# A change to a kernel

A Trainium2 kernel in raw Bass. Each change is traced through the code before it is run; then its result is given, and at the end why.

## The inputs

From the reference program:

~~~python
D_MODEL = 1024
BATCH = 1
SEQ = 256
DEPTH = 1
GLA_HEADS = 4
GLA_DK = 128
GLA_DV = 256
GLA_RANK = 16
GLA_TAU = 16.0
GLA_CHUNK = 64
MOBA_HEADS = 8
MOBA_DH = 64
MOBA_BLOCK = 256
MOBA_TOPK = 3
MOBA_Q_CHUNK = 16
REL_BUCKETS = 32
REL_MAX_DIST = 128
D_FF = 2816
CONV_W = 3
EPS = 1e-6
N_BRANCHES = 2
NEG_INF = -1e30
GLA_QK_W = GLA_HEADS * GLA_DK
GLA_V_W = GLA_HEADS * GLA_DV
MOBA_W = MOBA_HEADS * MOBA_DH
IN_SPLITS = (GLA_QK_W, GLA_QK_W, GLA_V_W, GLA_V_W, GLA_RANK, MOBA_W, MOBA_W, MOBA_W, N_BRANCHES * D_MODEL)
D_IN = 2 * GLA_QK_W + 2 * GLA_V_W + GLA_RANK + 3 * MOBA_W + N_BRANCHES * D_MODEL
D_MIX = D_MODEL
SB_HEADS = 8
SB_HEAD_DIM = 64
SB_WIDTH = SB_HEADS * SB_HEAD_DIM
POOL_WINDOWS = (2, 4, 8, 16)
POOL_GROUPS = len(POOL_WINDOWS)
POOL_WIDTH = D_MIX - SB_WIDTH
POOL_GROUP_DIM = POOL_WIDTH // POOL_GROUPS
IN_PROJ_COLS = 3 * SB_WIDTH + POOL_WIDTH
Q_BLOCK = 128
N_MEM = 256
MEM_HEADS = 4
MEM_HEAD_DIM = D_MODEL // MEM_HEADS
N_EXPERTS = 32
TOP_K = 4
def setup_inputs(seed=0):
    out = dict(first_inputs(seed))
    for name, value in second_inputs(seed + 1).items():
        if name != "x":
            out[name + "_2"] = value
    for name, value in third_inputs(seed + 2).items():
        if name != "x":
            out[name + "_3"] = value
    return out
def setup_inputs(seed=0):
    import zlib
    import numpy as np
    out = dict(_drawn_inputs(seed))
    spreads = {}
    factors = {'g_mem_q_2': 3.033,
     'b_expert_in_2': 5.637,
     'b_expert_out_2': 5.234,
     'l0_ffn1_norm_3': 3.948,
     'l0_a_q_norm_3': 8.0,
     'l0_a_k_norm_3': 8.0,
     'l0_idx_k_norm_3': 4.017,
     'l0_b_q_norm_3': 6.838,
     'l0_b_k_norm_3': 7.09,
     'l0_b_lq1_3': 3.402,
     'l0_b_lk1_3': 4.471,
     'l0_b_subln_3': 5.632,
     'l0_mem_norm_3': 8.0,
     'l0_mem_src_norm_3': 8.0,
     'l0_mem_q_norm_3': 8.0,
     'l0_mem_k_norm_3': 8.0,
     'l0_ffn2_norm_3': 7.668,
     'l1_ffn1_norm_3': 8.0,
     'l1_mix_norm_3': 8.0,
     'l1_c_q_norm_3': 8.0,
     'l1_c_k_norm_3': 8.0,
     'l1_c_rel_bias_3': 2.872,
     'l1_mem_norm_3': 8.0,
     'l1_mem_src_norm_3': 8.0,
     'l1_mem_q_norm_3': 8.0,
     'l1_mem_k_norm_3': 8.0,
     'l1_ffn2_norm_3': 28.255}
    for name, (base, spread) in spreads.items():
        noise = np.random.default_rng([zlib.crc32(name.encode()), seed]).standard_normal(out[name].shape)
        drawn = base * np.exp(spread * noise) if base else spread * noise
        out[name] = jnp.asarray(drawn.astype(out[name].dtype))
    for name, factor in factors.items():
        out[name] = (out[name] * factor).astype(out[name].dtype)
    return out
~~~

## The kernel

This version passes the check below. Parts that the changes do not touch are left out, as marked.

~~~python
import math
from contextlib import ExitStack
import numpy as np
import concourse.bass as bass
from concourse import mybir
F32 = mybir.dt.float32
ALU = mybir.AluOpType
ACT = mybir.ActivationFunctionType
AX_X = mybir.AxisListType.X
P = 128
T = 256
D = 1024
KT = D // P
CH = 4096
SLOTS = 5
# ... lines 16 to 19 left out
E = 32
# ... lines 21 to 23 left out
PAIRS = E // 2
PAIRS_FIRST = 12
# ... lines 26 to 54 left out
CONST, N_CONST = layout([("ident", P), ("ones", P), ("block64", P), ("cumsum", P), ("later", P),
                         ("mask64", 64), ("strict", T + P), ("pool_fix", 64), ("eps", 5), ("row32", 1),
                         ("number", 64), ("row", 1), ("upto", P), ("home", 1)])
# ... lines 58 to 64 left out
def constants():
# ... lines 66 to 77 left out
    first = np.arange(16)
    fix = [w / np.minimum(first + 1.0, w) for w in (2, 4, 8, 16)]
# ... lines 80 to 83 left out
    put("home", p // 2 * (6 * 2 * P) + p % 2)
# ... lines 85 to 191 left out
def build(nc, stream, small_d, const_d, onehot_d, x_d, mem2_d, mem3_d, b_down_d, tables_d, out_d):
    n_chunks = stream.shape[0]
    with ExitStack() as ctx:
        def sb(name, cols, parts=P):
            return ctx.enter_context(nc.sbuf_tensor(f"sb_{name}", [parts, cols], F32))
        WEIGHTS = sb("weights", SLOTS * CH + 2 * 1024 + KT * T)
# ... lines 198 to 202 left out
        A = sb("a", 8192)
# ... lines 204 to 209 left out
        def sem(name):
            if name not in sems:
                sems[name] = ctx.enter_context(nc.semaphore(name))
            return sems[name]
        banks = Banks([sem(f"bank{b}_filled") for b in range(8)], [sem(f"bank{b}_emptied") for b in range(8)])
        loaded = [sem(f"slot{s}_loaded") for s in range(SLOTS)]
# ... lines 216 to 224 left out
        def tiles(buf, n, first=0):
            return [tile(buf, first + i) for i in range(n)]
# ... lines 227 to 233 left out
        HOMES = [A[:, :], WEIGHTS[:, 2 * CH:4 * CH], WEIGHTS[:, 0:2 * CH], WEIGHTS[:, 4 * CH:6 * CH]]
        MOE_HOMES = len(HOMES)
        EXPERT_ROW = 2 * CH
        by_pairs = bass.AP(tensor=stream.tensor, offset=0, ap=[[P * EXPERT_ROW, 6 * E // 2], [EXPERT_ROW, P], [1, EXPERT_ROW]])
        by_experts = bass.AP(tensor=stream.tensor, offset=0, ap=[[CH, 6 * E * P - 2 * P + 2], [EXPERT_ROW, P], [1, CH]])
        MOE_FIRST = 35 + 14
        MOE_CHUNKS = 6
# ... lines 241 to 269 left out
        late(dict(full("n_mix2", X, lambda i: BOTH_GAINS[:, i:i + 1], H, eps_both),
                  first=dict(name="n_final", gain=gain_of("norm_final"), eps=eps6, then=1e-5)))
# ... lines 272 to 276 left out
        late(dict(full("l0_n1", X, lambda i: BOTH_GAINS[:, 8 + i:9 + i], H, eps_both),
                  first=dict(name="n_final2", gain=gain_of("g_final"), eps=eps5, then=1e-6)))
# ... lines 279 to 296 left out
        def half(buf, first, h, lo=0, n=T):
            t = (first + h // 2) * T + lo
# ... lines 299 to 332 left out
                   LOGA=SQ[:, 0:1024], T1=SQ[:, 1024:2048], ALR=O[0:33, 0:T], AT=TR[:, :])
        STATE = [None, R[:, 0:1024], R[:, 1024:2048], A[:, 5120:6144]]
        GATES = A[:, 4096:8192]
        def x_added(eng, name):
            for i in range(4):
                x_part_added(eng, name, i)
        def x_part_added(eng, name, i):
            if name in DOWNS:
                banks.wait_emptied(eng, (name, 4 if i < 2 else 3))
            else:
                banks.wait_emptied(eng, (name, i))
        SCALED = Q[:, 0:1024]
        STICK = T + P
        def stick(h, kind):
            at = (4 * (h % 2) + kind) * 512
            return A[:, at:at + STICK]
        POOLED, POOL_B = TR[:, 0:4 * T], EX[:, 0:4 * T]
        LOGIT, LOGIT_B, TOP4 = V[:, 2048:2120], [V[:, 2948 + 40 * t:2984 + 40 * t] for t in range(2)], V[:, 2128:2144]
        TOP_OF = [ST[:, 32 + 8 * t:40 + 8 * t] for t in range(2)]
        GATE_TOK, GATE_EXP, CHOSEN, PLACE = V[:, 2208:2272], V[:, 2272:2336], V[:, 2336:2400], V[:, 2400:2464]
        ROUTER_BIAS = V[:, 2468:2468 + E]
        TOP8, ZERO, IDX_W = ST[:, 32:40], ST[:, 56:58], ST[:, 40:56]
        H_TOK = R
        PAIR = 2 * LOT
        UPS = Q
        XG, HID = K[:, 0:KT * PAIR], K[:, KT * PAIR:2 * KT * PAIR]
        UPS_T = [V[:, 1024 * i:1024 * i + 512] for i in range(2)]
        SIG_T = [V[:, 1024 * i + 512:1024 * i + 768] for i in range(2)]
        Y_TOK, SPREAD = SQ[:, D:2 * D], SQ[:, 4 * PAIR:4 * PAIR + T]
        PICK, PICK_G = SQ[:, 0:2 * PAIR], SQ[:, 2 * PAIR:4 * PAIR]
        PAIR_CHUNKS = [(s, c) for c in range(MOE_CHUNKS) for s in range(2)]
        late_order = [2, 3, 0, 1, 4]
        loads_early = [sum(1 for c in range(MOE_FIRST) if c % PRE_SLOTS == s) if s < PRE_SLOTS else 0 for s in range(SLOTS)]
        PAIR_FILLS = [4, 3, 3, 3]
        GATHERED = [(3, 0), (2, 0)]
        MULTIPLIED = [(0, 0), (1, 0), (3, 1), (1, 1)]
        TURNED = [(2, 1), (0, 1), (3, 2), (0, 2)]
        RESULT = [(2, 2), (1, 2)]
        GATES_TURNED = (0, 3)
        class Lots:
            def __init__(self, tag, filled, emptied, base, loaded, transfers, freed):
                self.tag, self.filled, self.emptied, self.base = tag, filled, emptied, base
                self.loaded, self.transfers, self.freed = loaded, transfers, freed
            def sem(self, name):
                return sem(f"{self.tag}_{name}")
            def fill(self, i, bank, k):
                return i * PAIR_FILLS[bank] + (self.base[bank] + k)
            def wait_filled(self, eng, i, fill):
                eng.wait_ge(self.filled[fill[0]], self.fill(i, *fill) + 1)
            def wait_emptied(self, eng, i, fill):
# ... lines 383 to 388 stand in the diff
        MORE, MORE_OFF, MORE_POS = V[0:E, 2464:2496], V[:, 2496:2512], V[:, 2512:2516]
        MORE_OH, MORE_W, MORE_E = V[0:E, 2816:2864], V[0:E, 2864:2880], V[0:E, 2880:2896]
        MORE_HOME = V[0:E, 2896:2912]
        def index_head(pair, j):
            return 4 * (pair // 2) + pair % 2 + 2 * j
        SCORE, LEFT, LAM = A[:, 6144:6656], A[:, 6656:7168], R[:, 5 * T:5 * T + 128]
        COMBINED = [(Q[:, 0:1024], Q[:, 1024:2048], K[:, 0:1024]), (K[:, 1024:2048], O[:, 0:1024], O[:, 1024:2048])]
        TOKEN_SUMS, KEPT = [V[:, i * 512:(i + 1) * 512] for i in range(4)], [V[:, (8 + i) * T:(9 + i) * T] for i in range(4)]
        PROJECTED = {"b1": [("ka", 0), ("va", 0), ("va", 1), ("qb", 0), ("kb", 0), ("vb", 0), ("ra", 0), ("ra", 1)],
                     "b2": [("u2", 0), ("k2", 0), ("v2", 0)]}
        BY_TOKEN = {"va": lambda t: V[:, t * 1536:t * 1536 + 1024], "vb": lambda t: V[:, t * 1536 + 1024:(t + 1) * 1536],
                    "v2": lambda t: V[:, 2048 + t * 512:2560 + t * 512]}
        BY_FEATURE = {"ka": (K, None), "qb": (Q[:, 4 * T:], 0.125), "kb": (K[:, 4 * T:], None), "ra": (R, None),
                      "u2": (R, None), "k2": (R[:, 4 * T:], None)}
        for l in ("l0", "l1"):
            PROJECTED[l] = [(f"{l}_q", 1), (f"{l}_k", 0), (f"{l}_k", 1), (f"{l}_v", 0), (f"{l}_v", 1)]
            BY_TOKEN[f"{l}_v"] = lambda t: V[:, t * 1024:(t + 1) * 1024]
            BY_FEATURE[f"{l}_q"], BY_FEATURE[f"{l}_k"] = (Q, None), (K, None)
        four = [O[:, 0:1024], O[:, 1024:2048], V[:, 2048:3072], EX[:, :]]
        spare = [W[PRE_SLOTS][:, i * 1024:(i + 1) * 1024] for i in range(4)]
        FOUR_SPARE = {"b1": spare, "b2": spare, "l0": four, "l1": four}
        SUMS_AT = {"b1": W[PRE_SLOTS + 1][:, 0:2048], "b2": W[PRE_SLOTS + 1][:, 0:2048], "l0": A[:, 6144:8192], "l1": R[:, 0:2048]}
        kept_early = [W[PRE_SLOTS + 1][:, 2048 + i * T:2048 + (i + 1) * T] for i in range(4)]
        kept_late = [TR[:, i * T:(i + 1) * T] for i in range(4)]
        PROJECT_KEPT = {"b1": kept_early, "b2": kept_early, "l0": kept_late, "l1": kept_late}
        BY_LOG = ("n_pool", "n_sb", "l0_nq", "l0_nk", "l1_nq", "l1_nk")
        SCALED_BEFORE, n_scaled = {}, 0
        for l in ("b1", "b2", "l0", "l1"):
            for name, c in PROJECTED[l]:
                if name in BY_FEATURE:
                    SCALED_BEFORE.setdefault(name, n_scaled)
                    n_scaled += 2
        def units_scaled(eng, name, n):
            eng.wait_ge(sem("units_scaled"), SCALED_BEFORE[name] + n)
        def project_buffers(l, i):
            return [FOUR_SPARE[l][(3 * i + j) % 4] for j in range(3)]
        BY_SEVEN = FT // 2
        seven_at, seven_number, combined_number = {}, {}, {}
        DOWN_TILES = [range(4 * c, 4 * c + 4) for c in range(4)] + [range(16, 18), range(18, 22)]
        DOWNS = ["w_down", "l0_ffn1_down", "l0_ffn2_down", "l1_ffn1_down", "l1_ffn2_down"]
        DOWN_BANK = {1: 4, 5: 5, 2: 6, 6: 7, 4: 3, 3: 1, 7: 2}
        ACT_SUMS = [R[:, i * 1024:(i + 1) * 1024] for i in range(2)]
        PARTIAL = [V[:, 2048:2560], V[:, 2560:3072]]
        block = ctx.enter_context(nc.Block())
        @block.tensor
        def _(pe):
            chunk = [0]
            pending = [0]
            ring = [0]
            norm_count, squares_count = [0], [0]
# ... lines 439 to 447 left out
            def next_chunk():
                c = chunk[0]
                chunk[0] += 1
                moe_end = MOE_FIRST + MOE_CHUNKS * E
# ... lines 452 to 458 left out
                else:
                    pe.wait_ge(loaded[slot], 16 * (nth + 1))
# ... lines 461 to 468 left out
            def fm(name, src, chunks, pairs=False, norm=None, between={}):
                for c in range(chunks):
                    w = next_chunk()
                    for u in range(2):
                        b = ring_bank((name, 2 * c + u))
                        for m in range(2):
                            col = m * 256 + u * P if pairs else (2 * u + m) * P
                            for k in range(KT):
                                if norm and c == u == m == 0 and k % 2 == 0:
                                    norm_part(pe, norm, k // 2)
                                if name == "qa" and c == u == m == 0 and k == 4:
                                    pe.wait_ge(loaded[0], 16)
# ... lines 481 to 603 left out
            def first_sums(name):
                b = ring_bank((NORMS[name]["first"]["name"], 0))
# ... lines 606 to 793 left out
            def down_seven(name, ready):
                for c, tiles_ in enumerate(DOWN_TILES):
# ... lines 796 to 798 left out
                    half_n, first, last = len(tiles_) // 2, c == 0, c == len(DOWN_TILES) - 1
# ... lines 800 to 815 left out
                    for n in (1, 2, 6, 7, 4, 5, 3) if last else (1, 2, 5, 6, 4, 3, 7):
                        b = banks.begin(pe, (name, n), DOWN_BANK[n]) if first else DOWN_BANK[n]
# ... lines 818 to 821 left out
                        for m in range(4):
                            for k in range(half_n):
                                ins = mm(PS[b][:, m * P:(m + 1) * P], weights(k, m), moving(k), first and m == k == 0,
# ... lines 825 to 831 left out
            def swiglu(l, nth):
# ... lines 833 to 835 left out
                for c in range(1, BY_SEVEN):
                    seven_products(name, c)
                    if c == 1 and "first" in NORMS[f"{l}_n{nth}"]:
# ... lines 839 to 1094 left out
            b = ring_bank("router_bias")
            for half_ in range(2):
                ins = mm(PS[b][:, half_ * 16:half_ * 16 + 16], ones[0:1, :], S("b_router", half_ * 16, half_ * 16 + 16)[0:1, :],
                         True, True)
            ins.then_inc(banks.filled[b], 1)
            norm_done(pe, "n_moe")
            b = ring_bank("router")
            for t in range(2):
                for k in range(KT):
                    ins = mm(PS[b][:, t * E:(t + 1) * E], h[k][:, t * P:(t + 1) * P], S("w_router", k * E, (k + 1) * E),
                             k == 0, k == KT - 1)
                if t == 0:
                    late_sums("n_moe")
            ins.then_inc(banks.filled[b], 1)
            def turned_tokens(t):
                for u in range(2):
                    b = ring_bank(("h_tok", t, u))
                    for q in range(4):
                        ins = pe.transpose(PS[b][:, q * P:(q + 1) * P], h[4 * u + q][:, t * P:(t + 1) * P], ident)
                    ins.then_inc(banks.filled[b], 1)
            turned_tokens(0)
            pe.wait_ge(sem("chosen"), 2)
            b = ring_bank("places")
            mm(PS[b][:, 0:E], C("upto"), CHOSEN[:, 0:E], True, True)
            for col, first in ((E, C("upto")), (2 * E, ones)):
                mm(PS[b][:, col:col + E], ones, CHOSEN[:, 0:E], True, False)
                ins = mm(PS[b][:, col:col + E], first, CHOSEN[:, E:2 * E], False, True)
            ins.then_inc(banks.filled[b], 1)
            turned_tokens(1)
            for i in range(4):
                b = banks.begin(pe, ("moe", i), 4 + i)
                mm(PS[b][:, 0:1], ones, ZERO[:, 0:1], True, False, True)
            pe.wait_ge(sem("gates_ready"), 2)
            b = ring_bank("gates_turned")
            for t in range(2):
                ins = pe.transpose(PS[b][0:E, t * P:(t + 1) * P], GATE_TOK[:, t * E:(t + 1) * E], ident)
            ins.then_inc(banks.filled[b], 1)
            banks.wait_emptied(pe, "gates_turned")
            pe.wait_ge(sem("b_down_loaded"), 16)
            assert chunk[0] == MOE_FIRST and not pending[0]
            first_lots.base[:] = banks.fills[0:4]
            for t in range(2):
                for u in range(2):
                    banks.wait_emptied(pe, ("h_tok", t, u))
            def spread(last=False):
                for m in range(KT):
                    ins = pe.matmul(PS[4 + m // 2][:, (m % 2) * T:(m % 2 + 1) * T], Y_TOK[:, m * P:(m + 1) * P],
                                    SPREAD, start=False, stop=last, skip_group_check=True)
                    begun = ins if m == 0 else begun
# ... lines 1144 to 1150 stand in the diff
                    pe.wait_ge(L.emptied[fill[0]], L.fill(i, *fill))
                    return PS[fill[0]]
                def weights():
# ... lines 1154 to 1160 stand in the diff
                    ps = begin(TURNED[c])
                    for q in range(4):
                        ins = pe.transpose(ps[:, q * PAIR:(q + 1) * PAIR], UPS[:, c * 512 + q * P:c * 512 + (q + 1) * P], ident)
                        begun = ins if q == 0 else begun
                    ins.then_inc(L.filled[TURNED[c][0]], 1)
                    return begun
                pe.wait_ge(L.sem("picked"), i + 1)
                for g, fill in enumerate(GATHERED):
                    ps = begin(fill)
                    for q in range(4):
                        for t in range(2):
                            d = 4 * g + q
                            ins = pe.matmul(ps[:, q * PAIR:(q + 1) * PAIR], H_TOK[:, t * D + d * P:t * D + (d + 1) * P],
                                            PICK[:, t * PAIR:(t + 1) * PAIR], start=t == 0, stop=t == 1)
                    ins.then_inc(L.filled[fill[0]], 1)
                begin(MULTIPLIED[0])
                begin(MULTIPLIED[1])
                for fill in GATHERED:
                    L.wait_emptied(pe, i, fill)
                own = [slice(e * LOT, (e + 1) * LOT) for e in range(2)]
                freed = [0]
                def release(ins):
                    freed[0] += 1
                    ins.then_inc(L.freed, 1)
                for c in range(4):
                    w = weights()
                    ps = begin(MULTIPLIED[c])
                    for k in range(KT):
                        for e in range(2):
                            ins = pe.matmul(ps[own[e], :], XG[:, k * PAIR + e * LOT:k * PAIR + (e + 1) * LOT],
                                            w[e](k * 512, 512), start=k == 0, stop=k == KT - 1)
                    ins.then_inc(L.filled[MULTIPLIED[c][0]], 1)
                    if c:
                        release(turn(c - 1))
                    else:
                        release(spread())
                ps = [begin(fill) for fill in RESULT]
                for c in range(2):
                    w = weights()
# ... lines 1200 to 1205 stand in the diff
                            pe.wait_ge(L.sem("hidden"), i * 4 + 4)
                        for n in range(2):
                            for e in range(2):
                                ins = pe.matmul(ps[n][own[e], :], HID[:, k * PAIR + e * LOT:k * PAIR + (e + 1) * LOT],
                                                w[e]((k % 4) * D + n * 512, 512),
                                                start=k == 0, stop=k == KT - 1, skip_group_check=True)
                                if k == 4 * c and n == 0 and e == 0 and c:
                                    release(ins)
                                if k == KT - 1 and e == 1:
                                    ins.then_inc(L.filled[RESULT[n][0]], 1)
                    if c == 0:
                        turn(3)
                pe.wait_ge(L.sem("picked_gates"), i + 1)
                ps = begin(GATES_TURNED)
                for t in range(2):
                    ins = pe.transpose(ps[:, t * P:(t + 1) * P], PICK_G[:, t * PAIR:(t + 1) * PAIR], ident)
                    if t == 0:
                        release(ins)
                ins.then_inc(L.filled[GATES_TURNED[0]], 1)
                assert freed[0] == MOE_CHUNKS
            def results_copied(L, n):
                for b in range(4):
                    pe.wait_ge(L.emptied[b], n * PAIR_FILLS[b] + L.base[b])
            with pe.Fori(0, PAIRS_FIRST // 2) as d:
                pair(d, 0, first_lots)
                pair(d, 1, first_lots)
            results_copied(first_lots, PAIRS_FIRST)
            pe.wait_ge(sem("counted"), 1)
            with pe.If(pe.value_load(NUMS[0:1, 0:1]) > LOT):
                for t in range(2):
                    ins = pe.matmul(PS[0][0:E, 0:2], CHOSEN[:, t * E:(t + 1) * E], ones[:, 0:2], start=t == 0, stop=t == 1)
                ins.then_inc(sem("more_sums"), 1)
                pe.wait_ge(sem("more_steps"), 1)
                pe.matmul(PS[0][0:E, 0:2], C("strict")[0:E, 0:E], MORE[:, 8:10], start=True, stop=True
                          ).then_inc(sem("more_sums"), 1)
                pe.wait_ge(sem("more_steps"), 2)
                pe.matmul(PS[0][:, 0:MORE_LOTS], ones[0:E, :], MORE_E, start=True, stop=True)
                pe.matmul(PS[0][:, 2 * MORE_LOTS:3 * MORE_LOTS], ones[0:E, :], MORE_HOME, start=True, stop=True)
                pe.matmul(PS[0][:, MORE_LOTS:2 * MORE_LOTS], ones[0:E, :], MORE_W, start=True, stop=True
                          ).then_inc(sem("more_sums"), 1)
                pe.wait_ge(sem("more_listed"), 1)
                for b in range(4):
                    pe.sem_inc(more_lots.filled[b], 1)
                with pe.Fori(0, MORE_LOTS // 4) as d:
# ... lines 1250 to 1258 stand in the diff
            results_copied(first_lots, E // 2)
            spread(last=True)
            ring[0] = 0
            for l in ("l0", "l1"):
                swiglu(l, 1)
                begin_norm(f"{l}_nmix")
                fm(f"{l}_q", h, 1, norm=f"{l}_nmix", between={0: lambda: late_sums(f"{l}_nmix")})
                project_seven(l, 0)
                project_seven(l, 1)
                sums(f"{l}_nq")
                project_seven(l, 2)
                project_seven(l, 3)
                sums(f"{l}_nk")
                project_seven(l, 4)
                if l == "l0":
                    w = next_chunk()
                    b = ring_bank("ik")
                    for k in range(KT):
                        ins = mm(PS[b][:, 0:T], w[:, k * 512:k * 512 + P], h[k], k == 0, k == KT - 1)
                    ins.then_inc(banks.filled[b], 1)
                    b = ring_bank("iw")
                    for t in range(2):
                        for k in range(KT):
                            ins = mm(PS[b][:, t * 8:t * 8 + 8], h[k][:, t * P:(t + 1) * P],
                                     w[:, k * 512 + P:k * 512 + P + 8], k == 0, k == KT - 1)
                    ins.then_inc(banks.filled[b], 1)
                    end_chunk()
                    fm("iq", h, 1, between={0: lambda: sums("l0_nik")})
                    norm_done(pe, "l0_nik")
                    for u in range(2):
                        banks.wait_emptied(pe, ("iq", u))
                    for t in range(2):
                        for hp in range(0, 4, 2):
                            bs = [banks.begin(pe, ("idx", t, hp + m), 4 + hp + m) for m in range(2)]
                            for j in range(2):
                                for m, b in enumerate(bs):
                                    hh = index_head(hp + m, j)
                                    r0 = 64 * (hh % 2)
                                    ins = mm(PS[b][:, j * T:j * T + (t + 1) * P], half(R, 0, hh, t * P, P),
                                             R[r0:r0 + 64, 4 * T:4 * T + (t + 1) * P], True, True)
                                    if j:
                                        ins.then_inc(banks.filled[b], 1)
                    norm_done(pe, "l0_nq")
                    norm_done(pe, "l0_nk")
                    for c in range(2):
                        banks.wait_emptied(pe, ("l0_v", "common", c))
                    pe.wait_ge(sem("bias1_masked"), 2)
                    for i in range(4 + 2):
                        if i < 4:
# ... lines 1308 to 1347 left out
        def _(act):
# ... lines 1349 to 1359 left out
            def copies(name, dst, n, func=ACT.Copy, scale=1.0, first=0):
                for u in range(first, n):
# ... lines 1362 to 1373 left out
            def squares_only(name, ready):
# ... lines 1375 to 1378 left out
                for part in range(norm_parts(name)):
                    ready(act, part)
                    cols = slice(2 * part * T, min(2 * part + 2, n["n"]) * T)
                    if "first" in n:
                        for i in (2 * part, 2 * part + 1):
                            act.activation(tile(SQ, i), tile(n["src"], i), ACT.Square, scale=n["first"]["gain"](i))
# ... lines 1385 to 1390 left out
            def roots(name, units=None):
# ... lines 1392 to 1395 left out
                for u in range(-(-groups // 2)) if units is None else units:
# ... lines 1397 to 1399 left out
                    if name not in BY_LOG:
                        act.activation(sums_, PS[b][:, 0:g * T], ACT.Sqrt, bias=n["eps"],
                                       scale=n["inv"]).then_inc(banks.emptied[b], 1)
                        continue
# ... lines 1404 to 1411 left out
            def first_root(name):
                n = NORMS[name]
                b = banks.wait_filled(act, (n["first"]["name"], 0))
                act.activation(RSTD_X[:, :], PS[b][:, 0:T], ACT.Sqrt, bias=n["first"]["eps"],
# ... lines 1416 to 1470 left out
            def swiglu(l, nth, before):
# ... lines 1472 to 1486 left out
                for c in range(1, BY_SEVEN):
                    g = seven_number[name, c]
                    if c == 2 and "first" in NORMS[f"{l}_n{nth}"]:
# ... lines 1490 to 1607 left out
            for j in range(FT):
                if j in (3, 9):
                    name = {3: "n_memkv2", 9: "n_mem3"}[j]
                    squares_only(name, lambda eng, part: eng.wait_ge(sem(f"{name}_loaded"), 16))
# ... lines 1612 to 1675 left out
            def pair(i, L):
                def copy_of(fill, dst, cols=512):
                    L.wait_filled(act, i, fill)
                    act.activation(dst, PS[fill[0]][:, 0:cols], ACT.Copy).then_inc(L.emptied[fill[0]], 1)
                def sigmoid(c):
                    act.wait_ge(L.sem("gate"), i * 4 + (c + 1))
                    act.activation(SIG_T[c % 2], UPS_T[c % 2][:, 0:256], ACT.Sigmoid, scale=1.702).then_inc(L.sem("sigmoid"), 1)
                for g, fill in enumerate(GATHERED):
                    copy_of(fill, XG[:, g * 512:(g + 1) * 512])
                for c in range(4):
                    copy_of(MULTIPLIED[c], UPS[:, c * 512:(c + 1) * 512])
                    if c:
                        sigmoid(c - 1)
                sigmoid(3)
                for n in range(2):
                    copy_of(RESULT[n], Y_TOK[:, n * 512:(n + 1) * 512])
                copy_of(GATES_TURNED, SPREAD, cols=T)
            with act.Fori(0, PAIRS_FIRST) as i:
                pair(i, first_lots)
            with act.If(act.value_load(NUMS[0:1, 0:1]) > LOT):
# ... lines 1696 to 1698 left out
                with act.Fori(0, MORE_LOTS // 2) as i:
                    pair(i, more_lots)
            with act.Fori(PAIRS_FIRST, PAIRS) as i:
                pair(i, first_lots)
# ... lines 1703 to 1761 left out
        def _(dve):
# ... lines 1763 to 1793 left out
            def late_norm(name, x_part, meanwhile=lambda: None):
                n = NORMS[name]
                def add_squares(part):
                    dve.wait_ge(sem("norm_squares"), squares_number[name] + part + 1)
                    if part:
                        if "first" in n:
# ... lines 1800 to 1809 left out
                if "first" in n:
                    dve.tensor_tensor(tile(R, 0), tile(R, 0), tile(R, 1), ALU.add)
                    link(dve.tensor_tensor(tile(SQ, 0), tile(SQ, 0), tile(SQ, 1), ALU.add))
                    dve.scalar_tensor_tensor(out=tile(SQ, 0), in0=tile(R, 0), scalar=n["first"]["then"], in1=tile(SQ, 0),
# ... lines 1814 to 1837 left out
            def first_norm(name):
                f = NORMS[name]["first"]
# ... lines 1840 to 1917 left out
            def combine(name, c):
                slot, nth = seven_at[name, c]
                dve.wait_ge(loaded[slot], 16 * (nth + 1))
# ... lines 1921 to 1931 left out
            def project_combine(l, i):
                name, c = PROJECTED[l][i]
                slot, nth = seven_at[name, c]
                dve.wait_ge(loaded[slot], 16 * (nth + 1))
# ... lines 1936 to 1982 left out
            def down_sums(name, c, acts):
# ... lines 1984 to 1986 left out
                dve.wait_ge(loaded[slot], 16 * (nth + 1))
# ... lines 1988 to 2037 left out
            def swiglu(l, nth, x_part):
# ... lines 2039 to 2055 left out
                for c in range(1, BY_SEVEN):
# ... lines 2057 to 2061 left out
                    if c == 3 and "first" in NORMS[f"{l}_n{nth}"]:
# ... lines 2063 to 2149 left out
            for c in range(3):
                for u in range(2):
                    b = banks.wait_filled(dve, ("kv", c, u))
                    new = STATE[c + 1][:, u * 512:(u + 1) * 512]
                    if c == 0:
                        dve.tensor_copy(new, PS[b][:, :]).then_inc(banks.emptied[b], 1)
                        continue
# ... lines 2157 to 2186 left out
            def convolve(j):
# ... lines 2188 to 2190 left out
                for k, s in ((1, 1), (0, 2)):
                    for m in range(2):
                        c = m * FT + j
                        last = dve.scalar_tensor_tensor(out=e[:, m * T + s:(m + 1) * T], in0=u[:, m * T:(m + 1) * T - s],
# ... lines 2195 to 2330 left out
            def pick(i, L, e, place):
# ... lines 2332 to 2335 left out
                ins.then_inc(L.sem("picked"), 1)
                dve.wait_ge(L.filled[GATES_TURNED[0]], L.fill(i, GATES_TURNED[0], 0))
# ... lines 2338 to 2342 left out
                ins.then_inc(L.sem("picked_gates"), 1)
            def hidden(i, L, e):
                for c in range(4):
                    L.wait_filled(dve, i, TURNED[c])
# ... lines 2347 to 2353 left out
                    ins.then_inc(L.emptied[TURNED[c][0]], 1)
                    L.wait_emptied(dve, i, TURNED[c])
                    dve.tensor_scalar(g, g, 7.0, None, ALU.min).then_inc(L.sem("gate"), 1)
                    dve.tensor_scalar(u, u, 7.0, -7.0, ALU.min, ALU.max).then_inc(L.sem("up"), 1)
                    dve.wait_ge(L.sem("up"), i * 4 + (c + 1))
                    dve.scalar_tensor_tensor(out=u, in0=u, scalar=1.0, in1=g, op0=ALU.add, op1=ALU.mult
                                             ).then_inc(L.sem("gate_up"), 1)
                    dve.wait_ge(L.sem("gate_up"), i * 4 + (c + 1))
                    dve.wait_ge(L.sem("sigmoid"), i * 4 + (c + 1))
                    dve.tensor_tensor(HID[:, c * 256:(c + 1) * 256], u, SIG_T[c % 2], ALU.mult
                                      ).then_inc(L.sem("hidden"), 1)
            def first_lots_pair(i):
                expert = lambda s: i * 2 + s
                pick(i, first_lots, expert, lambda s, t: PLACE[:, bass.ds(expert(s) + t * E, 1)])
                hidden(i, first_lots, expert)
            with dve.Fori(0, PAIRS_FIRST) as i:
                first_lots_pair(i)
            with dve.If(dve.value_load(NUMS[0:1, 0:1]) > LOT):
# ... lines 2372 to 2394 left out
                link_more(dve.tensor_scalar(MORE_HOME, MORE_E, C("home")[0:E, :], None, ALU.mult))
# ... lines 2396 to 2402 left out
                with dve.Fori(0, MORE_LOTS // 2) as i:
# ... lines 2404 to 2415 left out
            with dve.Fori(PAIRS_FIRST, PAIRS) as i:
                first_lots_pair(i)
            x_part = x_added_part("moe")
            for l in ("l0", "l1"):
# ... lines 2420 to 2433 left out
                dve.wait_ge(sem(f"bias{nb}_loaded"), 32)
# ... lines 2435 to 2459 left out
                if l == "l0":
# ... lines 2461 to 2486 left out
                    for i in range(4 + 1):
                        for m in range(2 if i else 0):
                            banks.wait_emptied(dve, ("diff", "logits", i - 1, m))
                        if i:
                            first, second = 2 * i - 2, 2 * i - 1
                            dve.reciprocal(stat("rec", first), stat("sum", first))
                            link(dve.reciprocal(stat("rec", second), stat("sum", second)))
                            link(dve.tensor_scalar(stat("rec", second), stat("rec", second), ST[:, 29:30], None, ALU.mult))
                            for t in range(2):
                                e = ex(first)[:, keys(True, t)]
                                ins = dve.tensor_scalar(e, e, stat("rec", first)[:, t:t + 1], None, ALU.mult)
                            link(ins)
                            for t in range(2):
                                e = ex(first)[:, keys(True, t)]
# ... lines 2501 to 2504 left out
                        if i in (1, 2):
                            memory_keys(l, i - 1)
                        for m in range(2 if i < 4 else 0):
                            b = banks.wait_filled(dve, ("diff", "logits", i, m))
                            slot = 2 * i + m
                            maxima(b, slot, True)
                            dve.tensor_scalar(stat("nmax", slot), stat("max", slot), -1.0, None, ALU.mult
                                              ).then_inc(sem("diff_max"), 1)
                        for t, r in rounds[4 * i:4 * i + 4]:
                            eight_largest(t, r)
                    for t in range(2):
                        cols = keys(True, t)
                        ins = dve.tensor_tensor(LEFT[:, cols], LEFT[:, cols], SCORE[:, cols], ALU.not_equal)
                    link(ins)
                    for t in range(2):
                        cols = keys(True, t)
                        dve.tensor_scalar(ATT["dsa"]["mask"][:, cols], LEFT[:, cols], -1.0, -NEG, ALU.add, ALU.mult
                                          ).then_inc(sem("dsa_mask"), 1)
                    softmax_pairs("dsa")
                    norm_out("l0_nsub")
                    norm_done(dve, "l0_nsub")
                    dve.tensor_scalar(O[:, 4 * T:], O[:, 4 * T:], 1.0 - LAMBDA_INIT, None, ALU.mult).then_inc(sem("subln_scaled"), 1)
                else:
                    softmax_pairs("band", lambda p: memory_keys(l, (p - 3) // 2) if p in (3, 5) else None)
                norm_out(f"{l}_nmk")
                memory(l, f"{l}_nmem", x_added_part(f"{l}_w_out"))
                swiglu(l, 2, x_added_part(f"{l}_mem_o"))
                x_part = seven_added(f"{l}_ffn2_down", 0.5)
            for i in range(4):
                x_part(i)
        @block.sync
        def _(sp):
            def load(c, slot, dst):
                sp.dma_start(dst, stream[c]).then_inc(loaded[slot], 16)
            before = MOE_CHUNKS * E
            sp.dma_start(small[:, 0:ALL_GAINS], small_d[:, 0:ALL_GAINS]).then_inc(sem("gains_loaded"), 16)
            sp.dma_start(X[:, 0:4 * T], x_d[:, 0:4 * T]).then_inc(sem("x_loaded"), 16)
            sp.dma_start(W[0][:, 0:CH // 2], stream[before][:, 0:CH // 2]).then_inc(sem("first_half_loaded"), 16)
            sp.dma_start(X[:, 4 * T:], x_d[:, 4 * T:]).then_inc(sem("x_rest_loaded"), 16)
            sp.dma_start(W[0][:, CH // 2:], stream[before][:, CH // 2:]).then_inc(loaded[0], 16)
            sp.dma_start(const[:, :], const_d).then_inc(sem("const_loaded"), 16)
            sp.dma_start(small[:, ALL_GAINS:], small_d[:, ALL_GAINS:]).then_inc(sem("small_loaded"), 16)
            for c in range(1, PRE_SLOTS):
                load(before + c, c, W[c][:, :])
            whole = MOE_FIRST // PRE_SLOTS
            with sp.Fori(1, whole) as i:
                for s in range(PRE_SLOTS):
                    sp.wait_ge(released, i * PRE_SLOTS + (s + 1 - PRE_SLOTS))
                    load(i * PRE_SLOTS + (before + s), s, W[s][:, :])
# ... lines 2554 to 2563 stand in the diff
                if n == 0:
                    units_scaled(sp, "k2", 2)
                    banks.wait_emptied(sp, ("v2", "common", 0))
                    x_added(sp, "w_out2")
                elif n < 3:
                    sp.wait_ge(released, (MOE_FIRST - 1, MOE_FIRST)[n - 1])
                elif n == 3:
                    banks.wait_filled(sp, ("mem2_o", 3))
                else:
                    sp.wait_ge(released, MOE_FIRST + n - MOE_HOMES + 1)
                sp.dma_start(HOMES[home], by_pairs[n]).then_inc(first_lots.loaded[home], 16)
            with sp.Fori(1, PAIRS_FIRST // 2) as d:
                load_pair(d, 0)
                load_pair(d, 1)
            freed_before = MOE_FIRST + MOE_CHUNKS * E // 2
            tail = MOE_FIRST + MOE_CHUNKS * E
            sp.wait_ge(sem("counted"), 1)
            with sp.If(sp.value_load(NUMS[0:1, 0:1]) > LOT):
                sp.wait_ge(sem("more_listed"), 1)
                sp.wait_ge(released, MOE_FIRST + MOE_CHUNKS * PAIRS_FIRST)
                sp.sem_inc(more_lots.freed, MOE_HOMES)
                with sp.Fori(0, MORE_LOTS // 4) as d:
                    for p in range(2):
                        chunks = [sp.value_load(NUMS[0:1, bass.ds(d * 4 + (1 + MORE_LOTS + 2 * p + s), 1)], min_val=0,
                                                max_val=(E // 2 - 1) * 12 * P + 1) for s in range(2)]
                        for n in range(MOE_CHUNKS * p, MOE_CHUNKS * (p + 1)):
                            home = n % MOE_HOMES
                            sp.wait_ge(more_lots.freed, d * (2 * MOE_CHUNKS) + (n + 1))
                            for s in range(2):
# ... lines 2593 to 2601 stand in the diff
            whole = (n_chunks - tail) // SLOTS
            with sp.Fori(1, whole) as i:
                for j, s in enumerate(late_order):
                    sp.wait_ge(released, i * SLOTS + (freed_before + j + 1 - SLOTS))
                    load(i * SLOTS + (tail + j), s, W[s][:, :])
            for c in range(tail + whole * SLOTS, n_chunks):
                sp.wait_ge(released, c - tail + freed_before - SLOTS + 1)
                s = late_order[(c - tail) % SLOTS]
                load(c, s, W[s][:, :])
        @block.gpsimd
        def _(pool):
            pool.wait_ge(sem("x_rest_loaded"), 16)
            pool.dma_start(REV[:, :], onehot_d[:, 2 * TAB:2 * TAB + P]).then_inc(sem("onehot_loaded"), 16)
            pool.dma_start(A[:, 0:3 * TAB], onehot_d).then_inc(sem("onehot_loaded"), 16)
            for i, (n, src) in enumerate(((MIX_HEADS, EX[0:MIX_HEADS, 0:512]), (T5_HEADS, EX[0:T5_HEADS, 512:1024]),
                                          (BAND_HEADS, TR[0:BAND_HEADS, 0:512]))):
                banks.wait_emptied(pool, f"tab{i}")
                pool.dma_start(tables_d[i, 0:n, :], src).then_inc(sem("tables_stored"), 16)
            pool.wait_ge(sem("tables_stored"), 48)
            def load_bias(i, n, ready):
                ready()
                dst = A[:, 0:n * 512].rearrange("p (h q k) -> p h q k", h=n, q=2)
                for t in range(2):
                    src = bass.AP(tensor=tables_d.tensor, offset=i * 16 * TAB + P - P * t, ap=[[1, P], [TAB, n], [1, T]])
                    pool.dma_start(dst[:, :, t, :], src).then_inc(sem(f"bias{i}_loaded"), 16)
            def store():
                for part in (0, 2):
                    x_part_added(pool, "l1_ffn2_down", part)
                    cols = slice(part * 2 * T, (part + 2) * 2 * T)
                    pool.dma_start(out_d[:, cols], X[:, cols]).then_inc(sem("stored"), 16)
                pool.wait_ge(sem("stored"), 32)
            load_bias(0, MIX_HEADS, lambda: [banks.wait_filled(pool, "tab2")])
            for i in range(4):
                banks.wait_filled(pool, ("w_out", i))
            pool.dma_start(SOURCE2, mem2_d).then_inc(sem("n_memkv2_loaded"), 16)
            pool.dma_start(O[:, :], mem3_d).then_inc(sem("n_mem3_loaded"), 16)
            pool.wait_ge(sem("spread_cleared"), 1)
            pool.dma_start(Y_TOK[0:E, :], b_down_d).then_inc(sem("b_down_loaded"), 16)
            for l in ("l0", "l1"):
                n = {"l0": 1, "l1": 2}[l]
                load_bias(n, {"l0": T5_HEADS, "l1": BAND_HEADS}[l],
                          lambda: banks.wait_filled(pool, (f"{l}_ffn1_down", 3)))
                for key in [("iq", 0), ("iq", 1)] if l == "l0" else [("l1_v", "common", 1)]:
                    banks.wait_filled(pool, key)
                pool.dma_start(H[:, :], mem3_d).then_inc(sem(f"{l}_mem_loaded"), 16)
            store()
def arrays_of(inputs):
    const, onehot = constants()
    return {
        "stream": stream_of(inputs), "small": small_of(inputs), "const": const, "onehot": onehot,
# ... lines 2652 to 2668 left out
~~~

## The check

Each version is built for the chip and then run in the instruction-level simulator with its race detector on. The run must end, and the outputs must be finite and agree with the reference within bounds. A version can fail by a data race, a semaphore race, a deadlock, NaN or inf, wrong values, a read of memory that it has not written, or a refusal by the build. The simulator fills memory that was never written with NaN and refuses most reads of bytes that still belong to an earlier tile.

## Change 1, to the kernel above

~~~diff
--- before.py
+++ after.py
@@ -383,6 +383,7 @@
                 eng.wait_ge(self.emptied[fill[0]], self.fill(i, *fill) + 1)
         first_lots = Lots("expert", banks.filled, banks.emptied, [0] * 4, [sem(f"home{i}_loaded") for i in range(MOE_HOMES)], 1,
                           released)
+        last_rows = [sem(f"last_rows{k}_loaded") for k in range(4)]
         more_lots = Lots("more", [sem(f"more_bank{b}_filled") for b in range(4)],
                          [sem(f"more_bank{b}_emptied") for b in range(4)], [1] * 4,
                          [sem(f"more_home{i}_loaded") for i in range(MOE_HOMES)], 2, sem("more_chunks_released"))
@@ -1144,7 +1145,7 @@
                     if last and m % 2:
                         ins.then_inc(banks.filled[4 + m // 2], 1)
                 return begun
-            def pair(two, p, L):
+            def pair(two, p, L, in_parts=False):
                 i = two * 2 + p
                 used = [0]
                 def begin(fill):
@@ -1154,7 +1155,8 @@
                     n = MOE_CHUNKS * p + used[0]
                     used[0] += 1
                     home = n % MOE_HOMES
-                    pe.wait_ge(L.loaded[home], (two * 3 + (n // MOE_HOMES + 1)) * (16 * L.transfers))
+                    if not (in_parts and used[0] == MOE_CHUNKS):
+                        pe.wait_ge(L.loaded[home], (two * 3 + (n // MOE_HOMES + 1)) * (16 * L.transfers))
                     return [lambda at, cols, e=e: HOMES[home][:, e * CH + at:e * CH + at + cols] for e in range(2)]
                 def turn(c):
                     L.wait_emptied(pe, i, MULTIPLIED[c])
@@ -1200,6 +1202,8 @@
                     if c == 0:
                         pe.wait_ge(L.sem("hidden"), i * 4 + 2)
                     for k in range(4 * c, 4 * c + 4):
+                        if in_parts and c:
+                            pe.wait_ge(last_rows[k - 4], 16)
                         if k == 4:
                             pe.wait_ge(L.sem("hidden"), i * 4 + 3)
                         if k == 6:
@@ -1250,9 +1254,9 @@
                     pair(d, 0, more_lots)
                     pair(d, 1, more_lots)
                 results_copied(more_lots, MORE_LOTS // 2)
-            with pe.Fori(PAIRS_FIRST // 2, PAIRS // 2) as d:
+            for d in range(PAIRS_FIRST // 2, PAIRS // 2):
                 pair(d, 0, first_lots)
-                pair(d, 1, first_lots)
+                pair(d, 1, first_lots, in_parts=d == PAIRS // 2 - 1)
             for b in range(4):
                 banks.skip(b, PAIR_FILLS[b] * (E // 2))
             chunk[0] += MOE_CHUNKS * E
@@ -2554,10 +2558,16 @@
             for c in range(whole * PRE_SLOTS, MOE_FIRST):
                 sp.wait_ge(released, c - PRE_SLOTS + 1)
                 load(before + c, c % PRE_SLOTS, W[c % PRE_SLOTS][:, :])
-            def load_pair(d, p):
+            def load_pair(d, p, in_parts=False):
                 for n in range(MOE_CHUNKS * p, MOE_CHUNKS * (p + 1)):
                     home = n % MOE_HOMES
                     sp.wait_ge(released, d * (2 * MOE_CHUNKS) + (MOE_FIRST + n + 1 - MOE_HOMES))
+                    if in_parts and n == 2 * MOE_CHUNKS - 1:
+                        by_row = lambda ap: ap.rearrange("p (e k n) -> p e k n", e=2, k=4)
+                        for k in range(4):
+                            sp.dma_start(by_row(HOMES[home])[:, :, k, :], by_row(by_pairs[d * (2 * MOE_CHUNKS) + n])[:, :, k, :]
+                                         ).then_inc(last_rows[k], 16)
+                        continue
                     sp.dma_start(HOMES[home], by_pairs[d * (2 * MOE_CHUNKS) + n]).then_inc(first_lots.loaded[home], 16)
             for n in range(2 * MOE_CHUNKS):
                 home = n % MOE_HOMES
@@ -2593,9 +2603,9 @@
                                 sp.dma_start(HOMES[home][:, s * CH:(s + 1) * CH], by_experts[chunks[s] + (n - MOE_CHUNKS * p) * (2 * P)]
                                              ).then_inc(more_lots.loaded[home], 16)
                 sp.wait_ge(more_lots.freed, MOE_HOMES + MOE_CHUNKS * MORE_LOTS // 2)
-            with sp.Fori(PAIRS_FIRST // 2, PAIRS // 2) as d:
+            for d in range(PAIRS_FIRST // 2, PAIRS // 2):
                 load_pair(d, 0)
-                load_pair(d, 1)
+                load_pair(d, 1, in_parts=d == PAIRS // 2 - 1)
             for j, s in enumerate(late_order):
                 sp.wait_ge(released, freed_before + j // 2 - 2)
                 load(tail + j, s, W[s][:, :])
~~~

### Trace

1. Hunks in order.
   - Hunk 1 adds four semaphores, `last_rows0_loaded` to `last_rows3_loaded`.
   - Hunk 2 gives PE's `pair` a flag `in_parts`.
   - Hunk 3 makes the wait on `L.loaded[home]` conditional in `weights()`.
   - Hunk 4 adds `pe.wait_ge(last_rows[k - 4], 16)` in the down product.
   - Hunk 5 unrolls PE's loop over d = 6, 7 and sets the flag for d = 7, p = 1.
   - Hunk 6 gives SP's `load_pair` the flag, with four DMAs in place of one for n = 11.
   - Hunk 7 unrolls SP's loop the same way.

2. Which chunk loses its wait? `PAIRS // 2` is 8, so the flag holds at d = 7, p = 1, which is pair 15. In `weights()`, n = 6 + used, and `used[0]` is raised before the test. The six calls therefore have n = 6..11, with `used[0]` = 1..6 at the test. Only n = 11 meets `used[0] == MOE_CHUNKS`. On SP, `n == 2 * MOE_CHUNKS - 1` is also 11. Both sides pick home 11 % 4 = 3, so they name the same chunk.

3. Counts on `home3_loaded`. Each d loads home 3 at n = 3, 7, 11. The wait is `(two * 3 + (n // MOE_HOMES + 1)) * 16`. At d = 6, n = 11 it is 21 * 16 = 336. At d = 7, n = 3 it is 22 * 16, and at n = 7 it is 23 * 16 = 368. The loads on this semaphore now number 8 * 3 - 1 = 23, so 368 is reached and nothing waits for 384 in the printed code. Homes 0 to 2 keep all 24 loads; for n = 10 the wait is (21 + 3) * 16 = 384, which is met.

4. Could two DMAs in flight fill one count early? Each `last_rows[k]` gets one DMA of 16 and one wait for 16. The Trainium skill's DMA page says only the full 16 shows that the data landed, and that two DMAs in flight should not share a semaphore. Four separate semaphores satisfy this, and completion in any order among the four does no harm.

5. Do the parts cover what each k reads? HOMES[3] is `WEIGHTS[:, 4 * CH:6 * CH]`, 8192 columns, ending at 24576. WEIGHTS has 5 * 4096 + 2048 + 2048 = 24576 columns, so this stays inside. The view `p (e k n)` with e = 2, k = 4 leaves n = 1024. Part k covers e * 4096 + k * 1024 .. + 1023 for e = 0, 1. PE reads `w[e]((k % 4) * D + n * 512, 512)`, that is e * 4096 + (k % 4) * 1024 + 0..1023. For k = 4 this is part 0, for k = 7 part 3. `last_rows[k - 4]` gives indices 0..3, in step.

6. Is the source the same region? `by_pairs[7 * 12 + 11]` is index 95 of 96. Its row of 8192 is contiguous and is split by the same view, so the element order matches the old whole copy. Dim 0 remains the partition on the SBUF side; later dims step 4096 and 1 inside the row. The slice form `[:, :, k, :]` matches `dst[:, :, t, :]` already used in `load_bias`, and the rearrange of a column slice is used there too. Dtypes are F32 both sides, legal for an SP DMA, in runs of 4 KiB.

7. Is the old content of home 3 finished with when the parts are issued? SP waits for released >= 84 + (49 + 11 + 1 - 4) = 141. The previous user is n = 7 of d = 7; the count after its release is 49 + 84 + 8 = 141. The wait still stands before the branch, so it covers all four DMAs.

8. Does any PE read slip in before its part? At c = 1, `weights()` returns lambdas and issues no read. The k loop starts with the new wait at k = 4, 5, 6, 7, before both n and both e. The matmul at k = 4, n = 0, e = 0 that carries `release(ins)` is behind it. That release frees n = 10 (home 2), whose last reads are earlier matmuls; the TensorE page says matmuls complete in program order. The waits for `hidden` at k = 4 and 6 remain, on 15 * 4 + 3 = 63 and 64.

9. Are later writes to home 3 ordered after the parts? The last release is on the transpose at `t == 0`, after all k and so after all four part waits. `freed_before` is 49 + 96 = 145. The loads wait: j = 0, 1 for 143, j = 2, 3 for 144, j = 4 for 145. Slots 2, 3 are home 1 (n = 9, count 143), slots 0, 1 are home 2 (n = 10, count 144), and slot 4 is in home 3 (n = 11, count 145). Nothing writes slot 4 before the fourth part has landed and been read. The owners of columns 5 * CH on are in lines left out; their accesses after the experts hang on the later `spread(last=True)` and were so placed before.

10. Does unrolling change values? PE used d only for i = 2d + p in wait counts: 12, 13, 14, 15. With plain integers `L.fill(i, bank, k)` gives the same numbers. `freed[0]` reaches 4 + 1 + 1 = 6 in each pair, so the assert holds. On SP, n stays static and d becomes an integer; the first trip at n = 0, d = 6 waits for 72 + 46 = 118, as the register form gave. ACT and DVE still run `Fori(PAIRS_FIRST, PAIRS)` on their own counters, with no dependence on another engine's loop form.

11. Can it hang? SP at 141 needs the release of n = 7, which PE makes in pair 15 after `weights()` for n = 6, 7, 8 at most. Loads of n = 8, 9, 10 are issued before n = 11 and need 138, 139, 140. PE's release of n = 7 comes after the c = 2 products, which use n = 8, already sent. No new cycle appears.

12. Do four more semaphores fit? The core has 256, of which some are reserved. The total cannot be formed, since many names are in lines left out. All four are made once, before the block, through `sem`, with fresh names starting at zero. SBUF and PSUM use do not grow.

13. Weighing. No printed line yields a race, wrong address or unmet wait. The riskiest new access is PE's read of home 3 without the chunk wait, closed by `pe.wait_ge(last_rows[k - 4], 16)` together with the matching view in step 5. What remains is the unseen semaphore total. The version is expected to pass.

Verdict before the run: it passes the check (chance of passing: 91 in 100).

### Result

The version passed the check.

## Why change 1 passed

A near version failed with a semaphore race:

~~~text
SemaphoreRace: PE (I-4252) waits for semaphore $125 home3_loaded >= 384, which can be met by SP (I-17666) (incremented it to 384) and also by SP (I-17669) (incremented it to 432): on hardware the wait may pass after either.
~~~

From that version to this one:

~~~diff
--- before.py
+++ after.py
@@ -384,4 +384,5 @@
         first_lots = Lots("expert", banks.filled, banks.emptied, [0] * 4, [sem(f"home{i}_loaded") for i in range(MOE_HOMES)], 1,
                           released)
+        last_rows = [sem(f"last_rows{k}_loaded") for k in range(4)]
         more_lots = Lots("more", [sem(f"more_bank{b}_filled") for b in range(4)],
                          [sem(f"more_bank{b}_emptied") for b in range(4)], [1] * 4,
@@ -1151,12 +1152,10 @@
                     pe.wait_ge(L.emptied[fill[0]], L.fill(i, *fill))
                     return PS[fill[0]]
-                arrived = [None]
                 def weights():
                     n = MOE_CHUNKS * p + used[0]
                     used[0] += 1
                     home = n % MOE_HOMES
-                    arrived[0] = (L.loaded[home], (two * 3 + (n // MOE_HOMES + 1)) * (16 * L.transfers))
                     if not (in_parts and used[0] == MOE_CHUNKS):
-                        pe.wait_ge(*arrived[0])
+                        pe.wait_ge(L.loaded[home], (two * 3 + (n // MOE_HOMES + 1)) * (16 * L.transfers))
                     return [lambda at, cols, e=e: HOMES[home][:, e * CH + at:e * CH + at + cols] for e in range(2)]
                 def turn(c):
@@ -1205,6 +1204,5 @@
                     for k in range(4 * c, 4 * c + 4):
                         if in_parts and c:
-                            semaphore, first = arrived[0]
-                            pe.wait_ge(semaphore, first + (k - 4) * 16)
+                            pe.wait_ge(last_rows[k - 4], 16)
                         if k == 4:
                             pe.wait_ge(L.sem("hidden"), i * 4 + 3)
@@ -2569,5 +2567,5 @@
                         for k in range(4):
                             sp.dma_start(by_row(HOMES[home])[:, :, k, :], by_row(by_pairs[d * (2 * MOE_CHUNKS) + n])[:, :, k, :]
-                                         ).then_inc(first_lots.loaded[home], 16)
+                                         ).then_inc(last_rows[k], 16)
                         continue
                     sp.dma_start(HOMES[home], by_pairs[d * (2 * MOE_CHUNKS) + n]).then_inc(first_lots.loaded[home], 16)
~~~

The riskiest new read is PE's down product on the last pair. `if not (in_parts and used[0] == MOE_CHUNKS)` drops the chunk wait there, and home 3 arrives by four DMAs. `pe.wait_ge(last_rows[k - 4], 16)` keeps it right. Part k goes to `by_row(HOMES[home])[:, :, k, :]`, columns e * 4096 + k * 1024 onward, 1024 wide. These are the columns that `w[e]((k % 4) * D + n * 512, 512)` reads, and `.then_inc(last_rows[k], 16)` is the only increment of that semaphore.

The near version put all four increments on `first_lots.loaded[home]` and waited for `first + (k - 4) * 16`. With 23 earlier loads (368), `first` is 24 * 16 = 384. Its message says that `home3_loaded >= 384` can be met by SP's increment to 384 or by the one to 432. In issue order these are likely the first and fourth parts. A shared count does not say which rows landed.

The message states the checker's rule. The Trainium skill's page on DMA bandwidth and descriptors gives the chip's: with two DMAs in flight on one semaphore, the later one's early completions can fill the count, so each in-flight slot needs its own. The single-DMA form had no such overlap: SP waited on `released` before each reload of a home. Harm from the near version on a chip is not run.

The trace in hindsight. The forecast was right. Step 4 decided it, with step 5 matching each part to its reads.

Step 11 is false where it says "PE's release of n = 7 comes after the c = 2 products, which use n = 8". The c = 0 pass releases n = 6 with `release(spread())`. The c = 1 pass releases n = 7 with `release(turn(c - 1))`, which is `turn(0)`, after products that use n = 7. That is the second release of pair 15: 49 + 84 + 6 + 2 = 141. The absence of a cycle still holds.

Step 10 is false where it says "PE used d only for i = 2d + p in wait counts". The wait on `L.loaded[home]` in `weights()` also uses d directly, as `two * 3`. Step 3 counts that wait with plain d, so unrolling still leaves its values unchanged.

The pass settles, for the build and simulator, the semaphore total of step 12, which rested on left-out lines, and the unseen users of columns from `5 * CH` in step 9.

To carry over. When one DMA into a buffer is split so that a consumer can start on early parts, check that each part has its own semaphore, or that nothing else in flight can fill its count, and that each part's columns equal those read after its wait.
